# A change to a kernel

A Trainium2 kernel in Tile. Each change is traced through the code before it is run; then its result is given, and at the end why.

## The inputs

From the reference program:

~~~python
D_MODEL = 2048
BATCH = 1
SEQ = 512
DEPTH = 1
HEAD_DIM = 128
FOX_HEADS = 8
RET_HEADS = 8
FOX_WIDTH = FOX_HEADS * HEAD_DIM
RET_WIDTH = RET_HEADS * HEAD_DIM
N_BRANCH = 2
Q_BLOCK = 128
RET_CHUNK = 128
N_GROUPS = 4
EXPERTS_PER_GROUP = 8
N_EXPERTS = N_GROUPS * EXPERTS_PER_GROUP
TOP_K = 2
D_EXPERT = 512
EXPERT_BLOCK = 128
ROPE_BASE = 10000.0
EPS = 1e-6
IN_WIDTH = 3 * FOX_WIDTH + FOX_HEADS + 4 * RET_WIDTH + N_BRANCH * D_MODEL
kernel_name = 'fox_retnet_hier_moe_block'
_drawn_inputs = setup_inputs
def setup_inputs(seed: int = 0) -> dict:
    key = jax.random.key(seed)
    ks = jax.random.split(key, 20)
    f32 = jnp.float32
    nrm = lambda k, shape, scale: jax.random.normal(k, shape, f32) * scale
    x = jax.random.normal(ks[0], (BATCH, SEQ, D_MODEL), f32)
    offsets = jax.random.randint(ks[1], (BATCH, 1), 0, 1024, dtype=jnp.int32)
    positions = offsets + jnp.arange(SEQ, dtype=jnp.int32)[None, :]
    return {
        'x': x,
        'positions': positions,
        'norm_mix_w': 1.0 + nrm(ks[2], (DEPTH, D_MODEL), 0.02),
        'w_in': nrm(ks[3], (DEPTH, D_MODEL, IN_WIDTH), D_MODEL ** -0.5),
        'fox_b_f': 2.0 + nrm(ks[4], (DEPTH, FOX_HEADS), 0.1),
        'ret_gn_w': 1.0 + nrm(ks[5], (DEPTH, RET_WIDTH), 0.02),
        'w_branch': nrm(ks[6], (DEPTH, N_BRANCH, FOX_WIDTH, D_MODEL), FOX_WIDTH ** -0.5),
        'b_gate': nrm(ks[7], (DEPTH, N_BRANCH, D_MODEL), 0.01),
        'w_out': nrm(ks[8], (DEPTH, D_MODEL, D_MODEL), D_MODEL ** -0.5),
        'norm_ffn_w': 1.0 + nrm(ks[9], (DEPTH, D_MODEL), 0.02),
        'w_router_group': nrm(ks[10], (DEPTH, D_MODEL, N_GROUPS), D_MODEL ** -0.5),
        'b_router_group': nrm(ks[11], (DEPTH, N_GROUPS), 0.01),
        'w_router_expert': nrm(ks[12], (DEPTH, D_MODEL, N_EXPERTS), D_MODEL ** -0.5),
        'b_router_expert': nrm(ks[13], (DEPTH, N_EXPERTS), 0.01),
        'w1': nrm(ks[14], (DEPTH, N_EXPERTS, D_MODEL, D_EXPERT), D_MODEL ** -0.5),
        'w3': nrm(ks[15], (DEPTH, N_EXPERTS, D_MODEL, D_EXPERT), D_MODEL ** -0.5),
        'w2': nrm(ks[16], (DEPTH, N_EXPERTS, D_EXPERT, D_MODEL), D_EXPERT ** -0.5),
        'norm_final_w': 1.0 + nrm(ks[17], (D_MODEL,), 0.02),
    }
def setup_inputs(seed=0):
    import zlib
    import numpy as np
    out = dict(_drawn_inputs(seed))
    spreads = {}
    factors = {'ret_gn_w': 4.189,
     'b_gate': 8.0,
     'b_router_group': 22.255,
     'b_router_expert': 4.861,
     'norm_final_w': 7.997,
     'fox_b_f': 3.283,
     'norm_ffn_w': 3.441}
    for name, (base, spread) in spreads.items():
        noise = np.random.default_rng([zlib.crc32(name.encode()), seed]).standard_normal(out[name].shape)
        drawn = base * np.exp(spread * noise) if base else spread * noise
        out[name] = jnp.asarray(drawn.astype(out[name].dtype))
    for name, factor in factors.items():
        out[name] = (out[name] * factor).astype(out[name].dtype)
    return out
~~~

## The kernel

This version passes the check below.

~~~python
import math
from contextlib import ExitStack
import concourse.bass as bass
import concourse.tile as tile
from concourse import mybir
from concourse.bass import ds, IndirectOffsetOnAxis
from concourse.masks import make_identity
from concourse._compat import with_exitstack
F32 = mybir.dt.float32
F32R = mybir.dt.float32r
BF = mybir.dt.bfloat16
I32 = mybir.dt.int32
AF = mybir.ActivationFunctionType
OP = mybir.AluOpType
AX = mybir.AxisListType
PSUM = bass.MemoryType.PSUM
DRAM = bass.MemoryType.DRAM
P = 128
D = 2048
T = 512
NT = T // P
KT = D // P
H = 8
NG = 4
EPG = 8
NE = 32
DE = 512
SLOTS = 64
MAXBLK = 15
EPS = 1e-6
NEG = -1e30
ROPE_BASE = 10000.0
def units_a():
    u = []
    for q in range(2):
        u += [("fv", q, g) for g in range(4)]
        for h in range(4 * q, 4 * q + 4):
            u += [("fq", h, 0), ("fk", h, 0)]
    for q in range(2):
        u += [("rv", q, g) for g in range(4)]
        for h in range(4 * q, 4 * q + 4):
            u += [("rq", h, 0), ("rk", h, 0), ("rg", h, 0)]
    for j in range(KT):
        u += [("g0", j, 0), ("g1", j, 0)]
    u += [("br", j, 0) for j in range(KT)]
    for c in range(4):
        u += [("wo", c, g) for g in range(4)]
    return u
class Stream:
    def __init__(self, nc, raw, split):
        self.nc, self.raw, self.split = nc, raw, split
        self.src, self.cur, self.half = None, None, 2
    def first(self, src):
        self.cur, self.half = self.raw.tile([P, 2, 2048], F32, name="wraw"), 0
        self.src = src
    def unit(self, src_of=None):
        nc = self.nc
        if self.half == 2:
            self.cur, self.half = self.raw.tile([P, 2, 2048], F32, name="wraw"), 0
            nc.sync.dma_start(self.cur, src_of())
        w = self.cur[:, self.half, :]
        hi = self.split.tile([P, 2048], F32R, name="whi")
        lo = self.split.tile([P, 2048], F32R, name="wlo")
        n = 2048
        if self.src is not None:
            n = 512 if self.half == 0 else 2048
        for q in range(2048 // n):
            c = slice(q * n, (q + 1) * n)
            if self.src is not None:
                nc.sync.dma_start(w[:, c], self.src[:, self.half, c])
                if n < 2048:
                    self.fill(q)
            nc.scalar.copy(hi[:, c], w[:, c])
            nc.vector.tensor_sub(lo[:, c], w[:, c], hi[:, c].bitcast(F32))
        self.half += 1
        if self.half == 2:
            self.src = None
        return hi, lo
def bcast_rows(src, off, n):
    return bass.AP(tensor=src.tensor, offset=src.offset + off, ap=[[0, P], [1, n]])
def rsqrt(nc, pool, v, n):
    t = pool.tile([P, n], F32, name="rs_t")
    w = pool.tile([P, n], F32, name="rs_w")
    nc.vector.tensor_scalar(t.bitcast(I32), v.bitcast(I32), 1, None, op0=OP.logical_shift_right)
    nc.vector.tensor_scalar(w.bitcast(I32), t.bitcast(I32), -1.0, float(0x5F3759DF),
                            op0=OP.mult, op1=OP.add)
    for _ in range(3):
        if n == 1:
            nc.vector.scalar_tensor_tensor(t, w, v, w, op0=OP.mult, op1=OP.mult)
        else:
            nc.vector.tensor_mul(t, w, w)
            nc.vector.tensor_mul(t, t, v)
        nc.vector.tensor_scalar(t, t, -0.5, 1.5, op0=OP.mult, op1=OP.add)
        nc.vector.tensor_mul(w, w, t)
    return w
@with_exitstack
def hybrid_block(ctx, tc, a, out, dbg=None):
    nc = tc.nc
    dbg = dbg or {}
    order = units_a()
    pool = lambda name, bufs=1, **k: tc.tile_pool(name=name, bufs=bufs, **k)
    hold = lambda name, bufs=1, **k: ctx.enter_context(pool(name, bufs, **k))
    def dump(name, ap, sl=None):
        if name in dbg:
            dst = dbg[name] if sl is None else dbg[name][sl]
            nc.sync.dma_start(dst, ap)
    ctx.enter_context(tc.manual_schedule(engines={mybir.EngineType.SP}))
    consts = hold("consts")
    small = hold("small", 3)
    dram = hold("dram", 1, space=DRAM)
    raw = hold("raw", 2)
    split = hold("split", 2)
    stream = Stream(nc, raw, split)
    pos = [0]
    def unit(kind, i, g=0):
        assert order[pos[0]] == (kind, i, g), (order[pos[0]], kind, i, g)
        k = pos[0]
        pos[0] += 1
        if k == 0:
            stream.first(a["wA"][0].rearrange("p (u n) -> p u n", u=2))
        return stream.unit(lambda: a["wA"][k // 2].rearrange("p (u n) -> p u n", u=2))
    nmw = consts.tile([P, KT], F32, name="nmw")
    nc.sync.dma_start(nmw, a["norm_mix_w"])
    ident = consts.tile([P, P], F32, name="ident")
    make_identity(nc, ident)
    nfw = consts.tile([P, KT], F32, name="nfw")
    nc.gpsimd.dma_start(nfw, a["norm_ffn_w"])
    gates_d = [[dram.tile([P, T], F32, name=f"gate{n}_{j}") for j in range(KT)] for n in range(2)]
    c_d = dram.tile([H, T], F32, name="c_d")
    ybuf = dram.tile([2 * T, D], F32, name="ybuf")
    scL = ExitStack()
    xin = scL.enter_context(pool("xload", 3, side="right"))
    scX = ExitStack()
    xp = scX.enter_context(pool("xn", 1))
    xh = xp.tile([P, KT, T], F32R, name="xh")
    xl = xp.tile([P, KT, T], F32R, name="xl")
    scP = ExitStack()
    pj = scP.enter_context(pool("pj", 4, space=PSUM))
    psS = scP.enter_context(pool("psS", 2, space=PSUM))
    psT = scP.enter_context(pool("psT", 2, space=PSUM))
    scT = ExitStack()
    ca = scT.enter_context(pool("ca", 1, reuse_waits="tile"))
    at = scT.enter_context(pool("at", 2, reuse_waits="tile"))
    def work(name, shape=(P, T), dtype=F32):
        return at.tile(list(shape), dtype, name=name, tag="work", bufs=6)
    rcol = ca.tile([P, NT], F32, name="rcol")
    rrow = ca.tile([P, T], F32, name="rrow")
    xts = {}
    def load_x(g, part=None):
        if g not in xts:
            xts[g] = xin.tile([P, 4, T], F32, name="xt")
        xt = xts[g]
        parts = range(4) if part is None else (part,)
        nc.sync.dma_start(xt[:, parts[0]:parts[-1] + 1], a["xT"][:, 4 * g + parts[0]:4 * g + parts[-1] + 1])
        for kk in parts:
            k = 4 * g + kk
            nc.scalar.activation(xh[:, k], xt[:, kk], AF.Copy, scale=nmw[:, k:k + 1])
            nc.vector.scalar_tensor_tensor(xl[:, k], xt[:, kk], nmw[:, k:k + 1], xh[:, k].bitcast(F32),
                                           op0=OP.mult, op1=OP.subtract)
    stream.fill = lambda q: load_x(0, q)
    def inv_rms():
        ss = small.tile([P, NT], F32, name="ss4")
        for t in range(NT):
            xt = xin.tile([P, D], F32, name="xt")
            nc.sync.dma_start(xt, a["x"][t * P:(t + 1) * P])
            nc.scalar.activation(xt, xt, AF.Square, accum_out=ss[:, t:t + 1])
        nc.vector.tensor_scalar(ss, ss, 1.0 / D, EPS, op0=OP.mult, op1=OP.add)
        nc.vector.tensor_copy(rcol, rsqrt(nc, small, ss, NT))
        rr = psT.tile([P, NT, P], F32, name="pt")
        for t in range(NT):
            nc.tensor.matmul(rr[:, t], rcol[:, t:t + 1].to_broadcast([P, P]), ident, start=True, stop=True)
        nc.scalar.copy(rrow, rr.rearrange("p a b -> p (a b)"))
    def proj_T(kind, i):
        hi, lo = unit(kind, i)
        acc = pj.tile([P, T], F32, name="acc")
        for k in range(KT):
            wh, wl = hi[:, k * P:(k + 1) * P], lo[:, k * P:(k + 1) * P]
            nc.tensor.matmul(acc, wh, xh[:, k], start=(k == 0), stop=False)
            nc.tensor.matmul(acc, wh, xl[:, k], start=False, stop=False)
            nc.tensor.matmul(acc, wl, xh[:, k], start=False, stop=(k == KT - 1))
        return acc
    def proj_V(kind, q):
        v = [at.tile([P, T], F32, name="v", bufs=8) for _ in range(NT)]
        accs = [pj.tile([P, T], F32, name="acc") for _ in range(NT)]
        for g in range(4):
            if kind == "fv" and q == 0 and g:
                load_x(g)
            hi, lo = unit(kind, q, g)
            for t in range(NT):
                for kk in range(4):
                    k = 4 * g + kk
                    s = slice(t * P, (t + 1) * P)
                    wh, wl = hi[:, kk * T:(kk + 1) * T], lo[:, kk * T:(kk + 1) * T]
                    nc.tensor.matmul(accs[t], xh[:, k, s], wh, start=(k == 0), stop=False)
                    nc.tensor.matmul(accs[t], xh[:, k, s], wl, start=False, stop=False)
                    nc.tensor.matmul(accs[t], xl[:, k, s], wh, start=False, stop=(k == KT - 1))
        if kind == "fv" and q == 0:
            inv_rms()
        for t in range(NT):
            nc.scalar.activation(v[t], accs[t], AF.Copy, scale=rcol[:, t:t + 1])
        return v
    v = proj_V("fv", 0)
    cq = ca.tile([P, NT, H], F32, name="cq")
    def decay():
        wf = xin.tile([P, KT, H], F32, name="wf", bufs=1)
        nc.gpsimd.dma_start(wf, a["w_f"])
        wfs = xin.tile([P, KT, 40], F32R, name="wfs", bufs=1)
        zz = work("zz", (P, KT, 24))
        nc.vector.memset(zz, 0.0)
        nc.vector.tensor_copy(wfs[:, :, H:32], zz)
        nc.vector.tensor_copy(wfs[:, :, 0:H], wf)
        nc.vector.tensor_sub(wfs[:, :, 32:40], wf, wfs[:, :, 0:H].bitcast(F32))
        acc = pj.tile([P, T], F32, name="acc")
        for k in range(KT):
            nc.tensor.matmul(acc[:40], wfs[:, k], xh[:, k], start=(k == 0), stop=False)
            nc.tensor.matmul(acc[:40], wfs[:, k], xl[:, k], start=False, stop=(k == KT - 1))
        bf = ca.tile([H, 1], F32, name="bf")
        nc.gpsimd.dma_start(bf, a["fox_b_f"])
        z = work("z", (H, T))
        e = work("e", (H, T))
        m = work("m", (H, T))
        c = work("c", (H, T))
        nc.scalar.copy(e, acc[32:40])
        nc.vector.tensor_add(z, acc[0:H], e)
        nc.vector.tensor_mul(z, z, rrow[0:H])
        nc.vector.tensor_scalar_add(z, z, bf)
        nc.vector.scalar_tensor_tensor(e, z, -1.0, z, op0=OP.mult, op1=OP.max)
        nc.scalar.activation(e, e, AF.Exp, scale=-1.0)
        nc.scalar.activation(e, e, AF.Ln, bias=1.0)
        nc.vector.scalar_tensor_tensor(m, z, 0.0, e, op0=OP.min, op1=OP.subtract)
        nc.vector.memset(e, 1.0)
        nc.vector.tensor_tensor_scan(c, e, m, 0.0, op0=OP.mult, op1=OP.add)
        nc.gpsimd.dma_start(c_d, c)
        pt = psT.tile([P, 4, P], F32, name="pt")
        for t in range(NT):
            nc.tensor.transpose(pt[:, t, :H], c[:, t * P:(t + 1) * P], ident[:H, :H])
        nc.vector.tensor_copy(cq, pt[:, :, :H])
        dump("c", c)
    zero = at.tile([P, P], F32, name="zero", bufs=1)
    nc.gpsimd.memset(zero, 0.0)
    def fox_head(h, v):
        acc = proj_T("fq", h)
        qT = at.tile([P, T], F32, name="qT")
        nc.vector.scalar_tensor_tensor(qT, acc, 1.0 / math.sqrt(P), rrow, op0=OP.mult, op1=OP.mult)
        acc = proj_T("fk", h)
        kT = at.tile([P, T], F32, name="kT")
        nc.vector.tensor_mul(kT, acc, rrow)
        ck = at.tile([P, T], F32, name="ck", bufs=1)
        nc.gpsimd.dma_start(ck, bcast_rows(c_d, h * T, T))
        po = psT.tile([P, 4, P], F32, name="pt")
        hs = slice((h % 4) * P, (h % 4 + 1) * P)
        for t in range(NT):
            n = (t + 1) * P
            ts_ = slice(t * P, n)
            S = psS.tile([P, T], F32, name="S")
            nc.tensor.matmul(S[:, :n], qT[:, ts_], kT[:, :n], start=True, stop=True)
            s = work("s")
            nc.vector.scalar_tensor_tensor(s[:, :n], S[:, :n], cq[:, t, h:h + 1], ck[:, :n],
                                           op0=OP.add, op1=OP.subtract)
            nc.gpsimd.affine_select(s[:, ts_], s[:, ts_], pattern=[[-1, P]], compare_op=OP.is_ge,
                                    fill=NEG, base=0, channel_multiplier=1)
            mx = small.tile([P, 1], F32, name="mx")
            nc.vector.reduce_max(mx, s[:, :n], axis=AX.X)
            nm = small.tile([P, 1], F32, name="nm")
            nc.vector.tensor_scalar_mul(nm, mx, -1.0)
            sm = small.tile([P, 1], F32, name="sm")
            nc.scalar.activation(s[:, :n], s[:, :n], AF.Exp, bias=nm, accum_out=sm)
            rs = small.tile([P, 1], F32, name="rs")
            nc.vector.reciprocal(rs, sm)
            nc.vector.tensor_scalar_mul(s[:, :n], s[:, :n], rs)
            pp = psS.tile([P, T], F32, name="S")
            for j in range(t + 1):
                nc.tensor.transpose(pp[:, j * P:(j + 1) * P], s[:, j * P:(j + 1) * P], ident)
            pT = work("pT")
            nc.vector.tensor_copy(pT[:, :n], pp[:, :n])
            for j in range(t + 1):
                nc.tensor.matmul(po[:, t], v[j][:, hs], pT[:, j * P:(j + 1) * P],
                                 start=(j == 0), stop=(j == t))
        done = nc.scalar.copy(oT[h], po.rearrange("p a b -> p (a b)"))
        with tc.issue_after(done.ins):
            nc.scalar.dma_start(ybuf[h * P:(h + 1) * P].rearrange("p (a b) -> p a b", b=P),
                                zero[:, None, :].to_broadcast([P, D // P, P]))
    def rope_tables():
        cst = ca.tile([P, 2], F32, name="cst")
        nc.gpsimd.dma_start(cst, a["rope"])
        pi = work("pi", dtype=I32)
        nc.gpsimd.dma_start(pi, bcast_rows(a["positions"], 0, T))
        ang = work("ang")
        kk = work("kk")
        cos = ca.tile([P, T], F32, name="cos")
        sin = ca.tile([P, T], F32, name="sin")
        nc.vector.tensor_copy(ang, pi)
        nc.vector.tensor_scalar_mul(ang, ang, cst[:, 0:1])
        nc.vector.tensor_scalar(kk, ang, 1.0 / (2 * math.pi), 12582912.0, op0=OP.mult, op1=OP.add)
        nc.vector.tensor_scalar(kk, kk, 12582912.0, None, op0=OP.subtract)
        c1, c2 = 6.28125, 2029.0 / 2 ** 20
        for c in (c1, c2, 2 * math.pi - c1 - c2):
            nc.vector.scalar_tensor_tensor(ang, kk, -c, ang, op0=OP.mult, op1=OP.add)
        nc.vector.tensor_scalar(ang, ang, 3.1415925, -3.1415925, op0=OP.min, op1=OP.max)
        nc.scalar.activation(sin, ang, AF.Sin)
        nc.vector.tensor_scalar_mul(sin, sin, cst[:, 1:2])
        nc.vector.scalar_tensor_tensor(kk, ang, -1.0, ang, op0=OP.mult, op1=OP.max)
        nc.vector.tensor_scalar(kk, kk, -1.0, math.pi / 2, op0=OP.mult, op1=OP.add)
        nc.scalar.activation(cos, kk, AF.Sin)
        nc.vector.tensor_mul(cos, cos, rrow)
        nc.vector.tensor_mul(sin, sin, rrow)
        return cos, sin
    def rotate(acc, cos, sin, name):
        sw = work("sw")
        nc.scalar.copy(sw[0:64], acc[64:128])
        nc.scalar.copy(sw[64:128], acc[0:64])
        r = at.tile([P, T], F32, name=name)
        nc.vector.tensor_mul(r, acc, cos)
        nc.gpsimd.tensor_mul(sw, sw, sin)
        nc.vector.tensor_add(r, r, sw)
        return r
    def ret_head(h, v, cos, sin, gnw):
        qr = rotate(proj_T("rq", h), cos, sin, "qT")
        kr = rotate(proj_T("rk", h), cos, sin, "kT")
        acc = proj_T("rg", h)
        rg = work("rg")
        sg = work("sg")
        nc.vector.tensor_mul(rg, acc, rrow)
        nc.scalar.activation(sg, rg, AF.Sigmoid)
        nc.vector.tensor_mul(rg, rg, sg)
        dec = at.tile([P, T], F32, name="ck", bufs=1)
        nc.gpsimd.dma_start(dec, a["decay"][h])
        W = []
        for j in range(NT):
            n = T - j * P
            S = psS.tile([P, T], F32, name="S")
            nc.tensor.matmul(S[:, :n], kr[:, j * P:(j + 1) * P], qr[:, j * P:], start=True, stop=True)
            w = work(f"W{j}", (P, n))
            nc.vector.tensor_mul(w, S[:, :n], dec[:, :n])
            W.append(w)
        po = psT.tile([P, 4, P], F32, name="pt")
        hs = slice((h % 4) * P, (h % 4 + 1) * P)
        for t in range(NT):
            for j in range(t + 1):
                nc.tensor.matmul(po[:, t], W[j][:, (t - j) * P:(t - j + 1) * P], v[j][:, hs],
                                 start=(j == 0), stop=(j == t))
        st = small.tile([P, NT, 6], F32, name="st")
        mv = small.tile([P, NT, 2], F32, name="mv")
        for t in range(NT):
            nc.vector.bn_stats(st[:, t], po[:, t])
            nc.vector.bn_aggr(mv[:, t], st[:, t])
        ve = small.tile([P, NT], F32, name="ve")
        nc.vector.tensor_scalar(ve, mv[:, :, 1], EPS, None, op0=OP.add)
        r = rsqrt(nc, small, ve, NT)
        on = work("on", (P, NT, P))
        for t in range(NT):
            nc.vector.tensor_scalar(on[:, t], po[:, t], mv[:, t, 0:1], r[:, t:t + 1],
                                    op0=OP.subtract, op1=OP.mult)
        pp = psS.tile([P, T], F32, name="S")
        for t in range(NT):
            nc.tensor.transpose(pp[:, t * P:(t + 1) * P], on[:, t], ident)
        nc.vector.scalar_tensor_tensor(oT[H + h], pp, gnw[:, h:h + 1], rg, op0=OP.mult, op1=OP.mult)
    decay()
    scL.close()
    scA = ExitStack()
    o_pool = scA.enter_context(pool("oT", 1, side="right", reuse_waits="tile"))
    oT = [o_pool.tile([P, T], F32, name=f"oT{i}") for i in range(2 * H)]
    for q in range(2):
        if q:
            v = proj_V("fv", q)
        for h in range(4 * q, 4 * q + 4):
            fox_head(h, v)
    cos, sin = rope_tables()
    gnw = ca.tile([P, H], F32, name="gnw")
    nc.gpsimd.dma_start(gnw, a["ret_gn_w"])
    for q in range(2):
        v = proj_V("rv", q)
        for h in range(4 * q, 4 * q + 4):
            ret_head(h, v, cos, sin, gnw)
    bg = ca.tile([P, 2, KT], F32, name="bg")
    nc.gpsimd.dma_start(bg, a["b_gate"])
    for j in range(KT):
        for n in range(2):
            acc = proj_T(f"g{n}", j)
            g = work("gs")
            nc.vector.tensor_mul(g, acc, rrow)
            nc.scalar.activation(g, g, AF.Sigmoid, bias=bg[:, n, j:j + 1])
            nc.scalar.dma_start(gates_d[n][j], g)
    for i in range(2 * H):
        dump("oT", oT[i], i)
    scT.close()
    scX.close()
    scO = ExitStack()
    os_pool = scO.enter_context(pool("os", 1, reuse_waits="tile"))
    oh = [os_pool.tile([P, T], F32R, name=f"oh{i}") for i in range(2 * H)]
    ol = [os_pool.tile([P, T], F32R, name=f"ol{i}") for i in range(2 * H)]
    for i in range(2 * H):
        nc.scalar.copy(oh[i], oT[i])
        nc.vector.tensor_sub(ol[i], oT[i], oh[i].bitcast(F32))
    scA.close()
    scM = ExitStack()
    mp = scM.enter_context(pool("mT", 1, side="right", reuse_waits="tile"))
    mh = [mp.tile([P, T], F32R, name=f"mh{j}") for j in range(KT)]
    ml = [mp.tile([P, T], F32R, name=f"ml{j}") for j in range(KT)]
    with pool("mtmp", 2, reuse_waits="tile") as mt:
        for j in range(KT):
            hi, lo = unit("br", j)
            gs, bs = [], []
            for n in range(2):
                g = mt.tile([P, T], F32, name=f"g{n}")
                nc.gpsimd.dma_start(g, gates_d[n][j])
                gs.append(g)
                b = pj.tile([P, T], F32, name="acc")
                for k in range(H):
                    i = n * H + k
                    wh, wl = hi[:, i * P:(i + 1) * P], lo[:, i * P:(i + 1) * P]
                    nc.tensor.matmul(b, wh, oh[i], start=(k == 0), stop=False)
                    nc.tensor.matmul(b, wh, ol[i], start=False, stop=False)
                    nc.tensor.matmul(b, wl, oh[i], start=False, stop=(k == H - 1))
                bs.append(b)
            nc.vector.tensor_mul(gs[0], bs[0], gs[0])
            nc.vector.tensor_mul(gs[1], bs[1], gs[1])
            nc.vector.tensor_add(gs[0], gs[0], gs[1])
            nc.scalar.copy(mh[j], gs[0])
            nc.vector.tensor_sub(ml[j], gs[0], mh[j].bitcast(F32))
            dump("mT", gs[0], j)
    scO.close()
    if "stop_m" in dbg:
        scM.close(); scP.close(); return
    hp = hold("h3", 1, reuse_waits="tile")
    h3 = [hp.tile([P, NT, D], BF, name=f"h3_{i}") for i in range(3)]
    ssh = consts.tile([P, NT, 4], F32, name="ssh")
    lgT = consts.tile([P, NT, NG + NE], F32, name="lgT")
    NR = NG + NE
    with pool("wr", 1, reuse_waits="tile") as wrp, pool("ht", 2, reuse_waits="tile") as ht:
        wr = wrp.tile([P, KT, NR], F32, name="wr")
        nc.gpsimd.dma_start(wr, a["w_router"])
        wrs = wrp.tile([P, KT, 100], F32R, name="wrs")
        zr = ht.tile([P, KT, 28], F32, name="zr", tag="l1", bufs=1)
        nc.vector.memset(zr, 0.0)
        nc.vector.tensor_copy(wrs[:, :, NR:64], zr)
        nc.vector.tensor_copy(wrs[:, :, 0:NR], wr)
        nc.vector.tensor_sub(wrs[:, :, 64:100], wr, wrs[:, :, 0:NR].bitcast(F32))
        lg = psT.tile([P, T], F32, name="lg", tag="pt")
        for c in range(4):
            cs = slice(c * T, (c + 1) * T)
            accs = [pj.tile([P, T], F32, name="acc") for _ in range(NT)]
            hc = ht.tile([P, NT, T], F32, name="hc", bufs=1)
            nc.gpsimd.dma_start(hc, a["x"].rearrange("(t p) d -> p t d", p=P)[:, :, cs])
            for g in range(4):
                hi, lo = unit("wo", c, g)
                for t in range(NT):
                    for kk in range(4):
                        k = 4 * g + kk
                        s = slice(t * P, (t + 1) * P)
                        wh, wl = hi[:, kk * T:(kk + 1) * T], lo[:, kk * T:(kk + 1) * T]
                        nc.tensor.matmul(accs[t], mh[k][:, s], wh, start=(k == 0), stop=False)
                        nc.tensor.matmul(accs[t], mh[k][:, s], wl, start=False, stop=False)
                        nc.tensor.matmul(accs[t], ml[k][:, s], wh, start=False, stop=(k == KT - 1))
            for t in range(NT):
                nc.vector.tensor_add(hc[:, t], accs[t], hc[:, t])
                sq = ht.tile([P, T], BF, name="sq", bufs=1)
                nc.scalar.activation(sq, hc[:, t], AF.Square, accum_out=ssh[:, t, c:c + 1])
            for k in range(4):
                d = 4 * c + k
                pt = psS.tile([P, T], F32, name="S")
                for t in range(NT):
                    nc.tensor.transpose(pt[:, t * P:(t + 1) * P], hc[:, t, k * P:(k + 1) * P], ident)
                hh = ht.tile([P, T], F32R, name="hh")
                hl = ht.tile([P, T], F32R, name="hl")
                nc.scalar.activation(hh, pt, AF.Copy, scale=nfw[:, d:d + 1])
                nc.vector.scalar_tensor_tensor(hl, pt, nfw[:, d:d + 1], hh.bitcast(F32),
                                               op0=OP.mult, op1=OP.subtract)
                nc.tensor.matmul(lg[:100], wrs[:, d], hh, start=(d == 0), stop=False)
                nc.tensor.matmul(lg[:100], wrs[:, d], hl, start=False, stop=(d == KT - 1))
            for t in range(NT):
                dump("h", hc[:, t], (slice(t * P, (t + 1) * P), cs))
                nc.scalar.copy(h3[0][:, t, cs], hc[:, t])
                nc.gpsimd.tensor_sub(hc[:, t], hc[:, t], h3[0][:, t, cs])
                nc.scalar.copy(h3[1][:, t, cs], hc[:, t])
                nc.gpsimd.tensor_sub(h3[2][:, t, cs], hc[:, t], h3[1][:, t, cs])
        l1 = ht.tile([NR, T], F32, name="l1", bufs=1)
        nc.scalar.copy(l1, lg[64:100])
        nc.vector.tensor_add(l1, lg[:NR], l1)
        pt = psS.tile([P, T], F32, name="S")
        pv = pt.rearrange("p (a b) -> p a b", a=NT)
        for t in range(NT):
            nc.tensor.transpose(pv[:, t, :NR], l1[:, t * P:(t + 1) * P], ident[:NR, :NR])
        nc.vector.tensor_copy(lgT, pv[:, :, :NR])
    scM.close()
    scP.close()
    dump("lgT", lgT)
    if "stop_h" in dbg:
        return
    scC = ExitStack()
    rp = scC.enter_context(pool("route", 1, reuse_waits="tile"))
    ones = rp.tile([P, P], BF, name="ones")
    nc.gpsimd.memset(ones, 1.0)
    upper = rp.tile([P, P], BF, name="upper")
    nc.gpsimd.affine_select(upper, ones, pattern=[[1, P]], compare_op=OP.is_gt, fill=0.0, base=0,
                            channel_multiplier=-1)
    idb = rp.tile([P, P], BF, name="idb")
    nc.gpsimd.tensor_copy(idb, ident)
    fold = rp.tile([P, P], F32, name="fold")
    half = P // 2
    nc.vector.tensor_add(fold[:, :half], ident[:, :half], ident[:, half:])
    nc.vector.tensor_add(fold[:, half:], ident[:, :half], ident[:, half:])
    slot1 = rp.tile([P, 2, SLOTS], F32, name="slot1")
    nc.gpsimd.iota(slot1, pattern=[[0, 2], [1, SLOTS]], base=1, channel_multiplier=0,
                   allow_small_or_imprecise_dtypes=True)
    rev = rp.tile([P, EPG], F32, name="rev")
    nc.gpsimd.iota(rev, pattern=[[-1, EPG]], base=EPG, channel_multiplier=0,
                   allow_small_or_imprecise_dtypes=True)
    iota32 = rp.tile([P, NE], F32, name="iota32")
    nc.gpsimd.iota(iota32, pattern=[[1, NE]], base=0, channel_multiplier=0,
                   allow_small_or_imprecise_dtypes=True)
    br = rp.tile([P, NR], F32, name="br")
    nc.gpsimd.dma_start(br, bcast_rows(a["b_router"], 0, NR))
    tok2 = rp.tile([P, NT], F32, name="tok2")
    nc.gpsimd.iota(tok2, pattern=[[2 * P, NT]], base=0, channel_multiplier=0,
                   allow_small_or_imprecise_dtypes=True)
    par2 = rp.tile([P, NT], F32, name="par2")
    nc.gpsimd.iota(par2, pattern=[[0, NT]], base=0, channel_multiplier=2,
                   allow_small_or_imprecise_dtypes=True)
    aux = rp.tile([P, NT, 40], BF, name="aux")
    nc.gpsimd.memset(aux[:, :, 5:8], -4096.0)
    nc.gpsimd.tensor_copy(aux[:, :, 3], tok2)
    nc.gpsimd.tensor_copy(aux[:, :, 4], par2)
    def f(name, *shape):
        return rp.tile([P] + list(shape), F32, name=name)
    def b3(ap, *shape):
        return ap.to_broadcast([P] + list(shape))
    vh, L = f("vh", NT), f("L", NT, NR)
    nc.vector.reduce_sum(vh, ssh, axis=AX.X)
    nc.vector.tensor_scalar(vh, vh, 1.0 / D, EPS, op0=OP.mult, op1=OP.add)
    rh = rsqrt(nc, rp, vh, NT)
    nc.vector.tensor_mul(L, lgT, b3(rh[:, :, None], NT, NR))
    nc.vector.tensor_add(L, L, b3(br[:, None, :], NT, NR))
    def first_max(src, n, name):
        m, s, m2, oh = f(name + "m", NT), f(name + "s", NT, n), f(name + "n", NT), f(name + "o", NT, n)
        nc.vector.reduce_max(m, src, axis=AX.X)
        nc.vector.tensor_tensor(s, src, b3(m[:, :, None], NT, n), op=OP.is_equal)
        nc.vector.tensor_mul(s, s, b3(rev[:, None, :n], NT, n))
        nc.vector.reduce_max(m2, s, axis=AX.X)
        nc.vector.tensor_tensor(oh, s, b3(m2[:, :, None], NT, n), op=OP.is_equal)
        return m, oh
    gm, ohg = first_max(L[:, :, :NG], NG, "fmg_")
    sel, es, es2 = f("sel", NT, NG, EPG), f("es", NT, EPG), f("es2", NT, EPG)
    nc.vector.tensor_mul(sel, L[:, :, NG:].rearrange("p t (g j) -> p t g j", g=NG),
                         b3(ohg[:, :, :, None], NT, NG, EPG))
    nc.vector.reduce_sum(es, sel.rearrange("p t g j -> p t j g"), axis=AX.X)
    m1, oh1 = first_max(es, EPG, "fme_")
    nc.vector.scalar_tensor_tensor(es2, oh1, NEG, es, op0=OP.mult, op1=OP.add)
    _, oh2 = first_max(es2, EPG, "fmd_")
    A1 = f("A1", NT, NG, EPG)
    A = rp.tile([P, NT, NE], BF, name="A")
    A2 = aux[:, :, 8:40]
    ohg_b = b3(ohg[:, :, :, None], NT, NG, EPG)
    nc.vector.tensor_mul(A1, ohg_b, b3(oh1[:, :, None, :], NT, NG, EPG))
    nc.vector.tensor_mul(A2.rearrange("p t (g j) -> p t g j", g=NG), ohg_b,
                         b3(oh2[:, :, None, :], NT, NG, EPG))
    nc.vector.tensor_add(A, A1.rearrange("p t g j -> p t (g j)"), A2)
    psA = scC.enter_context(pool("psA", 2, space=PSUM))
    psG = scC.enter_context(pool("psG", 2, space=PSUM))
    psR = scC.enter_context(pool("psR", 2, space=PSUM))
    psY = scC.enter_context(pool("psY", 2, space=PSUM))
    rk = psY.tile([P, NT, NE], F32, name="rk", tag="y")
    for t in range(NT):
        for u in range(t):
            nc.tensor.matmul(rk[:, t], ones, A[:, u], start=(u == 0), stop=False)
        nc.tensor.matmul(rk[:, t], upper, A[:, t], start=(t == 0), stop=True)
    rank1 = f("rank1", NT, NE)
    nc.vector.scalar_tensor_tensor(rank1, rk, 1.0, A, op0=OP.add, op1=OP.mult)
    def split3(dst, src):
        r = f("s3", NT)
        nc.vector.tensor_copy(dst[:, :, 0], src)
        nc.vector.tensor_sub(r, src, dst[:, :, 0])
        nc.vector.tensor_copy(dst[:, :, 1], r)
        nc.vector.tensor_sub(dst[:, :, 2], r, dst[:, :, 1])
    split3(aux, rh)
    auxw = rp.tile([P, NT, 3], BF, name="auxw")
    cp = scC.enter_context(pool("cx", 2, reuse_waits="tile"))
    raw2 = scC.enter_context(pool("raw2", 1, reuse_waits="tile"))
    split2 = scC.enter_context(pool("split2", 1, reuse_waits="tile"))
    def prep(rsel, is2, eng, late=False):
        S = cp.tile([P, NT, P], BF, name="S")
        for t in range(NT):
            eng.tensor_scalar(S[:, t], slot1.rearrange("p a b -> p (a b)"), rsel[:, t:t + 1], None,
                              op0=OP.is_equal)
        ax = psY.tile([P, 40], F32, name="ax", tag="y")
        for t in range(NT):
            nc.tensor.matmul(ax, S[:, t], aux[:, t], start=(t == 0), stop=(t == NT - 1))
        rs = cp.tile([P, 1], F32, name="rs", bufs=3)
        nc.vector.reduce_sum(rs, ax[:, 0:3], axis=AX.X)
        xs = cp.tile([P, KT, 2, SLOTS], F32R, name="xs")
        for g in range(2):
            ks = slice(8 * g, 8 * g + 8)
            gp = psG.tile([P, 8, SLOTS], F32, name="gp")
            for d in range(8):
                for t in range(NT):
                    for i in range(3):
                        nc.tensor.matmul(gp[:, d], h3[i][:, t, (8 * g + d) * P:(8 * g + d + 1) * P],
                                         S[:, t, :SLOTS], start=(t == 0 and i == 0),
                                         stop=(t == NT - 1 and i == 2))
            xg = cp.tile([P, 8, SLOTS], F32, name="xg", bufs=1)
            nc.vector.tensor_mul(xg, gp, b3(nfw[:, ks, None], 8, SLOTS))
            nc.scalar.copy(xs[:, ks, 0], xg)
            nc.vector.tensor_sub(xs[:, ks, 1], xg, xs[:, ks, 0].bitcast(F32))
        if late:
            ws = psY.tile([P, 3], F32, name="ws", tag="y")
            for t in range(NT):
                nc.tensor.matmul(ws, S[:, t], auxw[:, t], start=(t == 0), stop=(t == NT - 1))
            wsl = cp.tile([P, 1], F32, name="wsl", bufs=1)
            nc.vector.reduce_sum(wsl, ws, axis=AX.X)
            sp = psR.tile([P, NT, P], F32, name="tr")
            for t in range(NT):
                nc.tensor.matmul(sp[:, t], S[:, t], idb, start=True, stop=True)
            sT = cp.tile([P, NT, P], F32R, name="sT", bufs=1)
            nc.scalar.copy(sT, sp)
            return xs, rs, (wsl, sT)
        ix = cp.tile([P, 1], F32, name="ix", bufs=3)
        idx = cp.tile([P, 1], I32, name="idx", bufs=3)
        nc.vector.reduce_sum(ix, ax[:, 3:6], axis=AX.X)
        nc.vector.scalar_tensor_tensor(idx, ix, 4096.0, is2(ax[:, 8:40]), op0=OP.add, op1=OP.add)
        return xs, rs, idx
    def gemm1(blk, unit):
        xs, rs, idx = blk
        res = []
        for n in range(2):
            acc = psA.tile([P, DE], F32, name="ab")
            for g in range(4):
                hi, lo = unit()
                for kk in range(4):
                    k = 4 * g + kk
                    st = xs[:, k].rearrange("p a b -> p (a b)")
                    nc.tensor.matmul(acc, st, hi[:, kk * DE:(kk + 1) * DE], start=(k == 0), stop=False)
                    nc.tensor.matmul(acc, st, lo[:, kk * DE:(kk + 1) * DE], start=False, stop=(k == KT - 1))
            sb = cp.tile([P, DE], F32, name=f"ab{n}", bufs=1)
            if n == 0:
                nc.scalar.activation(sb, acc, AF.Copy, scale=rs)
            else:
                nc.vector.tensor_scalar_mul(sb, acc, rs)
            tr = psR.tile([P, 4, P], F32, name="tr")
            for k in range(4):
                nc.tensor.matmul(tr[:, k], sb[:, k * P:(k + 1) * P], fold, start=True, stop=True)
            res.append(tr)
        sg = cp.tile([P, 4, SLOTS], F32, name="sg", bufs=1)
        nc.scalar.activation(sg, res[0][:, :, :SLOTS], AF.Silu)
        gg = cp.tile([P, 4, SLOTS], F32, name="gg", bufs=1)
        nc.vector.tensor_mul(gg, res[1][:, :, :SLOTS], sg)
        gs = cp.tile([P, 4, 2, SLOTS], F32R, name="gs")
        nc.scalar.copy(gs[:, :, 0], gg)
        last_ins.append(nc.vector.tensor_sub(gs[:, :, 1], gg, gs[:, :, 0].bitcast(F32)))
        return gs, idx
    last_ins = []
    def gemm2(blk, unit, late=False):
        gs, idx = blk
        if late:
            wsl, sT = idx
            ys = cp.tile([P, D], F32R, name="ys", bufs=1)
        else:
            ysb = cp.tile([SLOTS, D], F32, name="ysb", bufs=1)
        for c in range(4):
            hi, lo = unit()
            y = psY.tile([P, DE], F32, name="y")
            for k in range(4):
                st = gs[:, k].rearrange("p a b -> p (a b)")
                nc.tensor.matmul(y, st, hi[:, k * DE:(k + 1) * DE], start=(k == 0), stop=False)
                nc.tensor.matmul(y, st, lo[:, k * DE:(k + 1) * DE], start=False, stop=(k == 3))
            yt = cp.tile([SLOTS, DE], F32, name="yt")
            cs = slice(c * DE, (c + 1) * DE)
            if late:
                nc.scalar.activation(yt, y[SLOTS:], AF.Copy, scale=wsl[SLOTS:])
                nc.vector.scalar_tensor_tensor(yt, y[:SLOTS], wsl[:SLOTS], yt, op0=OP.mult, op1=OP.add)
                nc.scalar.copy(ys[:SLOTS, cs], yt)
                nc.vector.tensor_sub(ys[SLOTS:, cs], yt, ys[:SLOTS, cs].bitcast(F32))
            else:
                nc.scalar.copy(yt, y[SLOTS:])
                nc.vector.tensor_add(ysb[:, cs], y[:SLOTS], yt)
        if late:
            return sT, ys
        nc.gpsimd.indirect_dma_start(
            out=ybuf, out_offset=IndirectOffsetOnAxis(ap=idx[:SLOTS, :1], axis=0),
            in_=ysb, in_offset=None, bounds_check=2 * T - 1, oob_is_err=False)
    class Turn:
        def __init__(self, pools):
            self.pools, self.n = pools, {}
        def tile(self, *args, name, **kw):
            n = self.n[name] = self.n.get(name, -1) + 1
            return self.pools[n % len(self.pools)].tile(*args, name=name, **kw)
    stream.raw = Turn([raw, raw, raw2])
    stream.split = Turn([split, split, split2])
    def unit_of(e, first):
        left = iter([p for p in range(first, 6 if first else 4) for _ in range(2)])
        def nxt():
            p = next(left)
            return stream.unit(lambda: a["wM"][e, p].rearrange("p (u n) -> p u n", u=2))
        return nxt
    def prep_e(e):
        return prep(rank1[:, :, e], lambda c: c[:, e:e + 1], nc.gpsimd if e else nc.vector, e == NE - 1)
    def extra_blocks():
        cnt = psY.tile([P, NE], F32, name="cnt", tag="y")
        for t in range(NT):
            nc.tensor.matmul(cnt, ones, A[:, t], start=(t == 0), stop=(t == NT - 1))
        nb, gt, en, one = f("nb", NE), f("gt", NE), f("en", NE), f("one", NE)
        nc.vector.memset(one, 1.0)
        nc.vector.tensor_scalar(nb, cnt, float(SLOTS), None, op0=OP.is_gt)
        for i in range(2, T // SLOTS):
            nc.vector.tensor_scalar(gt, cnt, float(i * SLOTS), None, op0=OP.is_gt)
            nc.vector.tensor_add(nb, nb, gt)
        nc.vector.tensor_tensor_scan(en, one, nb, 0.0, op0=OP.mult, op1=OP.add)
        sta, it = f("sta", NE), f("it", 1)
        nc.vector.tensor_sub(sta, en, nb)
        nc.vector.memset(it, 0.0)
        nblk = rp.tile([P, 1], I32, name="nblk")
        nc.vector.tensor_copy(nblk, en[:, NE - 1:NE])
        eid = rp.tile([P, 1], I32, name="eid")
        return nblk, eid, sta, en, it
    def mixing():
        def softmax_parts(src, m, n, name):
            s, z = f(name + "x", NT, n), f(name + "z", NT)
            nc.vector.tensor_sub(s, src, b3(m[:, :, None], NT, n))
            nc.scalar.activation(s, s, AF.Exp)
            nc.vector.reduce_sum(z, s, axis=AX.X)
            nc.vector.reciprocal(z, z)
            return s, z
        _, pg = softmax_parts(L[:, :, :NG], gm, NG, "pg")
        pe, pz = softmax_parts(es, m1, EPG, "pe")
        nc.vector.tensor_mul(pe, pe, b3(pz[:, :, None], NT, EPG))
        wt, wsum, pt8 = f("wt", 2, NT), f("wsum", NT), f("pt8", NT, EPG)
        for n, oh in enumerate((oh1, oh2)):
            nc.vector.tensor_mul(pt8, pe, oh)
            nc.vector.reduce_sum(wt[:, n], pt8, axis=AX.X)
        nc.vector.tensor_add(wsum, wt[:, 0], wt[:, 1])
        nc.vector.reciprocal(wsum, wsum)
        nc.vector.tensor_mul(wsum, wsum, pg)
        for n in range(2):
            nc.vector.tensor_mul(wt[:, n], wt[:, n], wsum)
        wl, w2 = f("wl", NT), f("wl2", NT)
        nc.vector.tensor_mul(wl, wt[:, 0], A1.rearrange("p t g j -> p t (g j)")[:, :, NE - 1])
        nc.vector.tensor_mul(w2, wt[:, 1], A2[:, :, NE - 1])
        nc.vector.tensor_add(wl, wl, w2)
        split3(auxw, wl)
        return wt
    x0 = prep_e(0)
    prev = None
    for e in range(NE):
        cur = gemm1(x0, unit_of(e, 0))
        if e == 0:
            with tc.issue_after(last_ins[0].ins):
                nblk, eid, sta, en, it = extra_blocks()
                wtf = mixing()
        if e + 1 < NE:
            x0 = prep_e(e + 1)
        if e:
            gemm2(prev, unit_of(e - 1, 4))
        prev = cur
    sT, ys = gemm2(prev, unit_of(NE - 1, 4), True)
    fw = split.tile([P, D], F32, name="fw", tag="whi")
    nc.sync.dma_start(fw, bcast_rows(a["norm_final_w"], 0, D))
    yv = ybuf.rearrange("(t p k) d -> t p k d", p=P, k=2)
    def combine():
        for t in range(NT):
            yb = stream.raw.tile([P, 2, D], F32, name="wraw")
            nc.sync.dma_start(yb, yv[t])
            r = stream.split.tile([P, D], F32, name="wlo")
            ss = small.tile([P, 4], F32, name="ss4")
            for c in range(4):
                cs = slice(c * T, (c + 1) * T)
                pr = psY.tile([P, T], F32, name="y") if c % 2 else psA.tile([P, T], F32, name="ab")
                for i in range(3):
                    nc.tensor.matmul(pr, idb, h3[i][:, t, cs], start=(i == 0), stop=False)
                nc.tensor.matmul(pr, sT[:, t], ys[:, cs], start=False, stop=True)
                for n, base in ((0, pr), (1, r[:, cs])):
                    nc.vector.scalar_tensor_tensor(r[:, cs], yb[:, n, cs], wtf[:, n, t:t + 1], base,
                                                   op0=OP.mult, op1=OP.add)
                nc.scalar.activation(yb[:, 0, cs], r[:, cs], AF.Square, accum_out=ss[:, c:c + 1])
            v = small.tile([P, 1], F32, name="v1")
            nc.vector.reduce_sum(v, ss, axis=AX.X)
            nc.vector.tensor_scalar(v, v, 1.0 / D, EPS, op0=OP.mult, op1=OP.add)
            w = rsqrt(nc, small, v, 1)
            for c in range(2):
                cs = slice(c * D // 2, (c + 1) * D // 2)
                nc.vector.scalar_tensor_tensor(r[:, cs], r[:, cs], w, fw[:, cs], op0=OP.mult, op1=OP.mult)
                nc.scalar.dma_start(out[t * P:(t + 1) * P, cs], r[:, cs])
    combine()
    n_extra = nc.values_load(nblk[0:1, 0:1], min_val=0, max_val=MAXBLK)
    stream.raw, stream.split = raw2, split2
    with tc.If(n_extra > 0):
        with tc.For_i(0, n_extra, 1):
            ind, tmp, e1, base = f("ind", NE), f("tmp", NE), f("e1", 1), f("base", 1)
            nc.vector.tensor_scalar(ind, sta, it, None, op0=OP.is_le)
            nc.vector.tensor_scalar(tmp, en, it, None, op0=OP.is_gt)
            nc.vector.tensor_mul(ind, ind, tmp)
            nc.vector.tensor_mul(tmp, ind, iota32)
            nc.vector.reduce_sum(e1, tmp, axis=AX.X)
            nc.vector.tensor_copy(eid, e1)
            nc.vector.tensor_mul(tmp, ind, sta)
            nc.vector.reduce_sum(base, tmp, axis=AX.X)
            nc.vector.tensor_sub(base, it, base)
            nc.vector.tensor_scalar(base, base, 1.0, float(SLOTS), op0=OP.add, op1=OP.mult)
            rsel, tmp4 = f("rsel", NT), f("tmp4", NT, NE)
            nc.vector.tensor_mul(tmp4, rank1, b3(ind[:, None, :], NT, NE))
            nc.vector.reduce_sum(rsel, tmp4, axis=AX.X)
            nc.vector.tensor_scalar(rsel, rsel, base, None, op0=OP.subtract)
            nc.vector.tensor_scalar_add(it, it, 1.0)
            def is2(c):
                nc.vector.tensor_mul(tmp, c, ind)
                r = cp.tile([P, 1], F32, name="is2")
                nc.vector.reduce_sum(r, tmp, axis=AX.X)
                return r
            ev = nc.values_load(eid[0:1, 0:1], engines=[mybir.EngineType.SP], min_val=0, max_val=NE - 1)
            def unit_dyn(first):
                left = iter([p for p in range(first, 6 if first else 4) for _ in range(2)])
                def nxt():
                    p = next(left)
                    src = a["wM"][ds(ev, 1), p].rearrange("e p (u n) -> (e p) u n", u=2)
                    return stream.unit(lambda: src)
                return nxt
            gemm2(gemm1(prep(rsel, is2, nc.vector), unit_dyn(0)), unit_dyn(4))
        combine()
    scC.close()
def layout(i):
    import numpy as np
    c = np.ascontiguousarray
    w = {k: np.asarray(v) for k, v in i.items()}
    win = w["w_in"][0].reshape(KT, P, -1)
    off = {"fq": 0, "fk": 1024, "fv": 2048, "rq": 3080, "rk": 4104, "rv": 5128, "rg": 6152,
           "g0": 7176, "g1": 7176 + 2048}
    wb = w["w_branch"][0].reshape(2 * H, P, D)
    wo = w["w_out"][0].reshape(KT, P, D)
    order = units_a()
    wa = np.empty((len(order) // 2, P, 2, 2048), np.float32)
    for n, (kind, j, g) in enumerate(order):
        if kind in ("fv", "rv"):
            s = win[4 * g:4 * g + 4, :, off[kind] + 512 * j:off[kind] + 512 * (j + 1)]
        elif kind == "br":
            s = wb[:, :, 128 * j:128 * (j + 1)]
        elif kind == "wo":
            s = wo[4 * g:4 * g + 4, :, 512 * j:512 * (j + 1)]
        else:
            s = win[:, :, off[kind] + 128 * j:off[kind] + 128 * (j + 1)]
        wa[n // 2, :, n % 2] = s.transpose(1, 0, 2).reshape(P, 2048)
    wm = np.empty((NE, 6, P, 2, 2048), np.float32)
    for n, k in enumerate(("w1", "w3")):
        s = w[k][0].reshape(NE, 2, 2, 4, P, DE)
        wm[:, 2 * n:2 * n + 2] = s.transpose(0, 1, 4, 2, 3, 5).reshape(NE, 2, P, 2, 2048)
    s = w["w2"][0].reshape(NE, 4, P, 2, 2, 512)
    wm[:, 4:6] = s.transpose(0, 3, 2, 4, 1, 5).reshape(NE, 2, P, 2, 2048)
    half = P // 2
    inv = ROPE_BASE ** (-np.arange(half) / half)
    rope = np.stack([np.tile(inv, 2), np.repeat([-1.0, 1.0], half)], 1).astype(np.float32)
    lg = np.log1p(-(2.0 ** (-5.0 - np.arange(H))))
    df = np.arange(T)[None, :] - np.arange(P)[:, None]
    dec = np.where(df >= 0, np.exp(np.maximum(df, 0) * lg[:, None, None]) / math.sqrt(P), 0.0)
    return {
        "x": c(w["x"][0]), "positions": c(w["positions"]), "norm_mix_w": c(w["norm_mix_w"].reshape(KT, P).T),
        "xT": c(w["x"][0].T.reshape(KT, P, T).transpose(1, 0, 2)),
        "wA": wa.reshape(-1, P, 4096), "wM": wm.reshape(NE, 6, P, 4096),
        "w_f": c(win[:, :, 3072:3080].transpose(1, 0, 2)), "fox_b_f": c(w["fox_b_f"].reshape(H, 1)),
        "ret_gn_w": c(w["ret_gn_w"].reshape(H, P).T),
        "b_gate": c(w["b_gate"].reshape(2, KT, P).transpose(2, 0, 1)),
        "norm_ffn_w": c(w["norm_ffn_w"].reshape(KT, P).T),
        "w_router": c(np.concatenate([w["w_router_group"][0], w["w_router_expert"][0]], 1)
                      .reshape(KT, P, NG + NE).transpose(1, 0, 2)),
        "b_router": c(np.concatenate([w["b_router_group"], w["b_router_expert"]], 1)),
        "norm_final_w": c(w["norm_final_w"].reshape(1, D)),
        "rope": rope, "decay": c(dec.astype(np.float32)),
    }
def kernel(**inputs):
    import concourse.bacc as _bacc
    import concourse.tile as _tile
    from concourse import mybir as _mybir
    from concourse.bass_utils import run_bass_kernel_spmd as _run
    nc = _bacc.Bacc("TRN2", target_bir_lowering=False, num_devices=1)
    arrays, args = {}, {}
    for name, v in layout(inputs).items():
        arrays[f"in_{name}_dram"] = v
        args[name] = nc.dram_tensor(f"in_{name}_dram", v.shape, _mybir.dt.from_np(v.dtype),
                                    kind="ExternalInput").ap()
    out = nc.dram_tensor("out_0_dram", (T, D), F32, kind="ExternalOutput").ap()
    with _tile.TileContext(nc) as tc:
        hybrid_block(tc, args, out)
    r = _run(nc, [arrays], core_ids=[0])
    return r.results[0]["out_0_dram"].reshape(1, T, D)
~~~

## The check

Each version is built for the chip and then run in the instruction-level simulator with its race detector on. The run must end, and the outputs must be finite and agree with the reference within bounds. A version can fail by a data race, a semaphore race, a deadlock, NaN or inf, wrong values, a read of memory that it has not written, or a refusal by the build. The simulator fills memory that was never written with NaN and refuses most reads of bytes that still belong to an earlier tile. Tile gives a tile its slot at its first write; tiles of one tag take their slots in the order in which the code first writes them, while other ready work may be reordered; a deadlock over slots is found when the kernel is built.

## Change 1, to the kernel above

~~~diff
--- before.py
+++ after.py
@@ -740,6 +740,8 @@
     x0 = prep_e(0)
     prev = None
     for e in range(NE):
+        if e == NE - 1:
+            gemm2(prev, unit_of(e - 1, 4))
         cur = gemm1(x0, unit_of(e, 0))
         if e == 0:
             with tc.issue_after(last_ins[0].ins):
@@ -747,38 +749,54 @@
                 wtf = mixing()
         if e + 1 < NE:
             x0 = prep_e(e + 1)
-        if e:
+        if 0 < e < NE - 1:
             gemm2(prev, unit_of(e - 1, 4))
         prev = cur
     sT, ys = gemm2(prev, unit_of(NE - 1, 4), True)
     fw = split.tile([P, D], F32, name="fw", tag="whi")
-    nc.sync.dma_start(fw, bcast_rows(a["norm_final_w"], 0, D))
     yv = ybuf.rearrange("(t p k) d -> t p k d", p=P, k=2)
-    def combine():
-        for t in range(NT):
-            yb = stream.raw.tile([P, 2, D], F32, name="wraw")
-            nc.sync.dma_start(yb, yv[t])
+    def combine(first=False):
+        ybs = {}
+        def load_y(t):
+            ybs[t] = stream.raw.tile([P, 2, D], F32, name="wraw")
+            nc.sync.dma_start(ybs[t], yv[t])
+        load_y(0)
+        if first:
+            nc.sync.dma_start(fw, bcast_rows(a["norm_final_w"], 0, D))
+        for t in range(NT):
+            for u in range(t + 1, min(t + (3 if first else 1), NT)):
+                if u not in ybs:
+                    load_y(u)
+            if t not in ybs:
+                load_y(t)
+            yb = ybs[t]
             r = stream.split.tile([P, D], F32, name="wlo")
+            dg = cp.tile([P, P], F32, name="dg", tag="yt")
+            nc.gpsimd.tensor_scalar_mul(dg, ident, wtf[:, 1, t:t + 1])
             ss = small.tile([P, 4], F32, name="ss4")
             for c in range(4):
                 cs = slice(c * T, (c + 1) * T)
                 pr = psY.tile([P, T], F32, name="y") if c % 2 else psA.tile([P, T], F32, name="ab")
                 for i in range(3):
                     nc.tensor.matmul(pr, idb, h3[i][:, t, cs], start=(i == 0), stop=False)
+                nc.tensor.matmul(pr, dg, yb[:, 1, cs], start=False, stop=False)
                 nc.tensor.matmul(pr, sT[:, t], ys[:, cs], start=False, stop=True)
-                for n, base in ((0, pr), (1, r[:, cs])):
-                    nc.vector.scalar_tensor_tensor(r[:, cs], yb[:, n, cs], wtf[:, n, t:t + 1], base,
-                                                   op0=OP.mult, op1=OP.add)
-                nc.scalar.activation(yb[:, 0, cs], r[:, cs], AF.Square, accum_out=ss[:, c:c + 1])
+                nc.vector.scalar_tensor_tensor(r[:, cs], yb[:, 0, cs], wtf[:, 0, t:t + 1], pr,
+                                               op0=OP.mult, op1=OP.add)
+                nc.scalar.activation(pr, r[:, cs], AF.Square, accum_out=ss[:, c:c + 1])
             v = small.tile([P, 1], F32, name="v1")
             nc.vector.reduce_sum(v, ss, axis=AX.X)
             nc.vector.tensor_scalar(v, v, 1.0 / D, EPS, op0=OP.mult, op1=OP.add)
             w = rsqrt(nc, small, v, 1)
             for c in range(2):
                 cs = slice(c * D // 2, (c + 1) * D // 2)
-                nc.vector.scalar_tensor_tensor(r[:, cs], r[:, cs], w, fw[:, cs], op0=OP.mult, op1=OP.mult)
+                if c:
+                    nc.vector.scalar_tensor_tensor(r[:, cs], r[:, cs], w, fw[:, cs], op0=OP.mult, op1=OP.mult)
+                else:
+                    nc.scalar.activation(r[:, cs], r[:, cs], AF.Copy, scale=w)
+                    nc.gpsimd.tensor_mul(r[:, cs], r[:, cs], fw[:, cs])
                 nc.scalar.dma_start(out[t * P:(t + 1) * P, cs], r[:, cs])
-    combine()
+    combine(True)
     n_extra = nc.values_load(nblk[0:1, 0:1], min_val=0, max_val=MAXBLK)
     stream.raw, stream.split = raw2, split2
     with tc.If(n_extra > 0):
@@ -874,7 +892,7 @@
         args[name] = nc.dram_tensor(f"in_{name}_dram", v.shape, _mybir.dt.from_np(v.dtype),
                                     kind="ExternalInput").ap()
     out = nc.dram_tensor("out_0_dram", (T, D), F32, kind="ExternalOutput").ap()
-    with _tile.TileContext(nc) as tc:
+    with _tile.TileContext(nc, schedule_with_timeline_sim=True) as tc:
         hybrid_block(tc, args, out)
     r = _run(nc, [arrays], core_ids=[0])
     return r.results[0]["out_0_dram"].reshape(1, T, D)
~~~

### Trace

1. The hunks, in order.
- Hunk 1: at `e == NE - 1`, `gemm2(prev, unit_of(e - 1, 4))` is placed before `gemm1(x0, unit_of(e, 0))`. This touches the weight stream order, `gs`, `ysb`, `yt` and psY `y`.
- Hunk 2: the trailing guard becomes `0 < e < NE - 1`.
- Hunk 3: the `fw` load moves behind `load_y(0)`. The `yb` loads run up to two trips ahead when `first` is true (tag `wraw`, rings raw and raw2).
- Hunk 4: new tile `dg` [128,128] F32 in `cp`, tag `yt`, filled on GpSimd from `ident` and `wtf`.
- Hunk 5: a new matmul `dg` x `yb[:, 1, cs]` goes inside the `pr` group. One vector op goes away, and the Square output moves from `yb[:, 0, cs]` to `pr` in PSUM.
- Hunk 6: the first half of the final scaling goes to ScalarE (scale `w`) and then GpSimd (times `fw`).
- Hunk 7: `combine(True)` for the first call, `schedule_with_timeline_sim=True` at the context.

2. Hunks 1 and 2, is every block's gemm2 run exactly once? e=0: none. e=1: gemm2 of block 0 after prep_e(2). e=15: gemm2 of block 14. e=30: gemm2 of block 29, then `prev` is block 30. e=31: gemm2 of block 30 first, then gemm1(31), no prep, the trailing guard is false, and `prev = cur`. The late gemm2 takes block 31. All 32 blocks are covered.

3. Does the stream keep pairs whole? `unit_of(30, 4)` yields pairs 4,4,5,5, which is 4 units; `unit_of(31, 0)` yields 0,0,1,1,2,2,3,3, which is 8 units. `half` returns to 2 at the end of each call, so the lambda of each new call serves its own first load. SP order and consumer order move together, because both come from `unit()`. Each load has its consumer written right after it, so SP never waits for a slot whose reader needs a later load.

4. Buffers across the swap. `gs` has two slots: block 30's is read by gemm2(30) before block 31's is written. `xs` for 31 was written at e=30 and is still unread, with two slots. `idx` of block 30 is written in prep(30) during e=29; prep(31) is late and returns before creating one. `ysb` has one slot, released by the indirect DMA of block 29; block 30's write waits for it through Tile's tracking. Closed.

5. Hunk 3, the `wraw` slots. The MoE takes 32*6 = 192 pairs, so Turn's next index is 192, and 192 % 3 = 0: y0 in raw, y1 in raw, y2 in raw2, y3 in raw. SP order is y0, fw, y1, y2 (in trip t=0), then y3 (in trip t=1). y3 needs y0's slot. Readers of y0 are the four `dg` matmuls and four vector ops of t=0, all written before `load_y(3)` and needing y0, `dg`, `idb`, `h3`, `sT`, `ys` and `wtf`, none of them behind y3 on SP. At t=0 three y tiles are live in three slots (two raw, one raw2). At t=2 `range(3, 4)` finds 3 already present, and at t=3 the range is empty. No cycle.

6. y0's slot itself: it waits for weight pairs read by the last gemm1 and gemm2, whose loads are earlier on SP. The y loads read `ybuf`, written by indirect DMAs of blocks 0 to 30. The Trainium skill's DMA page says two DMAs are ordered only by waiting on the first one's completion semaphore; Tile records the `ybuf` read against those writes as one DRAM tile, so the moved gemm2(30), written before the loads, is covered.

7. `fw` first write now comes after y0. It uses split's `whi` tag directly. The last stream units are 381 and 382 in split and 383 in split2 (381 % 3 = 0). fw takes a slot after its old matmul reads finish; no later code writes `whi` in split, since the loop uses split2. First read of `fw` is in the scaling of t=0, written after the load, because `if first:` sits before the loop. The second combine runs with `first` false and reads the same live tile. Closed.

8. The non-first combine: y0 is loaded, and at t=0 `range(1, 1)` is empty. At t=1 `range(2, 2)` is empty and `t not in ybs` loads y1. raw2 has one slot; y0's readers are all written in trip 0. The same holds at t=3. `ybs` is local, so no stale tile from the first call is used. Closed.

9. Hunk 4: `dg` needs 512 bytes per partition, and a `yt` slot is already 512*4 = 2048 bytes, so the pool does not grow. Operands `ident`, `wtf` and `dg` are all SBUF, so GpSimd may touch them. `dg` holds two slots; dg(t=2) waits for the t=0 matmuls, which wait on nothing from dg(2). The four late `yt` tiles are written before dg(0), and their readers are inside gemm2. In the second combine `wtf` and `ident` are single-slot tiles never rewritten. Closed.

10. Hunk 5: is the product right? A matmul gives lhsT.T @ rhs; diag(w).T @ y gives w[p]*y[p, :], which is the removed `n = 1` term. Row p of `yb[:, 1]` is slot k=1 of token t*128+p, as `yv` sets out. Start is on the first `idb` matmul, stop on the `sT` matmul; the new one has neither flag, so it adds where bits are set across the whole bank's 512 columns. Operand dtypes are F32 with F32, the form used by `S` in `fox_head` with 512 columns. The group mixes bf16, F32 and F32R instructions, but each instruction is uniform and output is fp32.

11. Does the matmul mix in bad values? A zero off-diagonal times NaN would poison every row, unlike the removed elementwise op. All 1024 rows of `ybuf` need to be written: `fox_head` stores `ybuf[h * P:(h + 1) * P]` zeros for h=0..7, 8*128 = 1024 rows, 16*128 = 2048 columns each. Unserved tokens and expert 31's rows therefore read 0. Closed.

12. Vector op: in0 SBUF, scalar SBUF, in1 `pr` in PSUM, so one PSUM input. It writes `r` fresh, so `r` is not read before a write. Then Square reads `r` and writes `pr`, a 4-byte dtype, legal for ScalarE per the Trainium skill's PSUM page. That page also warns of two engines on one bank; here Square waits for `r` from the vector op, which finished its `pr` read, and the next matmul group on that slot waits for release after Square. The has_written bits are left by ScalarE, and the next group begins with start. `ss[:, c]` is filled for c=0..3 before `reduce_sum`.

13. Hunk 6: c=0: Copy with scale `w`, a [128,1] SBUF operand, in place on `r[:, 0:1024]`, after all four Squares since `w` depends on `ss`. GpSimd then multiplies by `fw[:, 0:1024]`, SBUF only. The out DMA on the scalar queue waits for GpSimd. Could ACT block GpSimd? That multiply needs only the preceding Copy and `fw`. c=1 keeps the vector form on 1024:2048, disjoint. `r` indices: 384 % 3 = 0, so r0 and r1 in split, r2 in split2, r3 in split after r0's DMAs. Product order is unchanged: r*w*fw.

14. Hunk 7: the flag's effect on ordering lies in builder lines not printed. Semaphores are generated from tracked accesses, and SP order stays manual. Nothing printed shows a tag whose first writes depend on one order among other ready work.

15. Weighing: no fault was found. The riskiest new access is the dense matmul over `yb[:, 1, cs]`, closed by the eight zero stores into `ybuf` in `fox_head`. Next is the y3 prefetch on SP, closed by y0's readers all standing before it. The remaining doubt is the scheduling flag. The forecast is that the version passes.

Verdict before the run: it passes the check (chance of passing: 82 in 100).

### Result

The version passed the check.

## Why change 1 passed

A near version read memory that it had not written, or went out of bounds:

~~~text
RuntimeError: Attempt to read data for sbuf tensor fw_22709 (id: 2472) accessed memory that's potentially conflicting with
  - whi_22653 (line 685, id: 2462)
~~~

From that version to this one:

~~~diff
--- before.py
+++ after.py
@@ -757,9 +757,18 @@
     yv = ybuf.rearrange("(t p k) d -> t p k d", p=P, k=2)
     def combine(first=False):
-        for t in range(NT):
-            yb = stream.raw.tile([P, 2, D], F32, name="wraw")
-            nc.sync.dma_start(yb, yv[t])
-            if first and t == 1:
-                nc.sync.dma_start(fw, bcast_rows(a["norm_final_w"], 0, D))
+        ybs = {}
+        def load_y(t):
+            ybs[t] = stream.raw.tile([P, 2, D], F32, name="wraw")
+            nc.sync.dma_start(ybs[t], yv[t])
+        load_y(0)
+        if first:
+            nc.sync.dma_start(fw, bcast_rows(a["norm_final_w"], 0, D))
+        for t in range(NT):
+            for u in range(t + 1, min(t + (3 if first else 1), NT)):
+                if u not in ybs:
+                    load_y(u)
+            if t not in ybs:
+                load_y(t)
+            yb = ybs[t]
             r = stream.split.tile([P, D], F32, name="wlo")
             dg = cp.tile([P, P], F32, name="dg", tag="yt")
~~~

The easiest place to break is the moved load of `fw`. The tile is declared with `fw = split.tile([P, D], F32, name="fw", tag="whi")`, so it shares slots with the weight tiles `whi`, and it owns a slot only from its first write.

In the passing version `if first: nc.sync.dma_start(fw, ...)` stands after `load_y(0)` and before `for t in range(NT)`. Both readers in trip 0, the GpSimd `tensor_mul` and the vector `scalar_tensor_tensor` over `fw[:, cs]`, therefore follow the write in code order.

The near version issued that load under `if first and t == 1`, inside the loop. Trip 0 had already read `fw` in its scaling, so no write preceded those reads. The message says that a read of `fw_22709` met memory potentially conflicting with `whi_22653`, an earlier tile of the same tag. The message does not name the reading instruction; it is likely the first `fw` read of trip 0.

The deciding rule is the check's: a tile gets its slot at its first write, and most reads of bytes that still belong to an earlier tile are refused. The second call, `first` false, reads the same tile, already written. The new `load_y` prefetch also holds: four y tiles take raw, raw, raw2, raw, and y3 waits only for trip 0's readers of y0.

On a chip. No chip run of this version is shown, and a pass in the simulator leaves that open.

The trace in hindsight. The forecast was right. Step 7 decided it: the `fw` load comes before the loop, so its first read follows the write. Recounts agree: 192 pairs, 384 units, `fw` after `whi` indices 381 and 382 in split, 8*128 = 1024 zeroed rows. Step 14 rests on builder lines that are not printed; the pass settles that doubt for the simulator. It likewise settles there the dense `dg` matmul of steps 10 and 11 and the prefetch of step 5. Step 15 ranked that matmul and the prefetch as riskiest, whereas the near version broke at step 7's place.

To carry over. When a load of a tile that shares a tag is moved next to or into a loop, check that it is issued before the first trip's readers in code order, for every value of the guard around it.
